# A change to a kernel

A Trainium2 kernel in Tile. Each change is traced through the code before it is run; then its result is given, and at the end why.

## The inputs

From the reference program:

~~~python
D_MODEL = 1024
BATCH = 1
SEQ = 2048
DEPTH = 1
DEC_BATCH = 8
DEC_SEQ = 4
PAST_LEN = 512
PAGE_SIZE = 128
MIX_WIDTH = D_MODEL
DIFF_WIDTH = MIX_WIDTH // 2
RET_WIDTH = MIX_WIDTH - DIFF_WIDTH
DIFF_V_DIM = 128
N_DIFF_HEADS = DIFF_WIDTH // DIFF_V_DIM
DIFF_QK_DIM = DIFF_V_DIM // 2
ROT_DIM = DIFF_QK_DIM // 4
ROPE_THETA = 500000.0
RET_V_DIM = 128
N_RET_HEADS = RET_WIDTH // RET_V_DIM
RET_QK_DIM = RET_V_DIM // 2
RET_THETA = 10000.0
RET_CHUNK = 128
Q_BLOCK = 128
D_FF = -(-8 * D_MODEL // (3 * 256)) * 256
NORM_EPS = 1e-6
SUBLN_EPS = 1e-5
SPLIT_SIZES = (
    N_DIFF_HEADS * 2 * DIFF_QK_DIM,
    N_DIFF_HEADS * 2 * DIFF_QK_DIM,
    N_DIFF_HEADS * DIFF_V_DIM,
    N_RET_HEADS * RET_QK_DIM,
    N_RET_HEADS * RET_QK_DIM,
    N_RET_HEADS * RET_V_DIM,
    RET_WIDTH,
)
IN_WIDTH = sum(SPLIT_SIZES)
SPLIT_POINTS = tuple(int(s) for s in np.cumsum(SPLIT_SIZES)[:-1])
kernel_name = 'hymba_diffattn_retnet_step'
_drawn_inputs = setup_inputs
def setup_inputs(seed: int = 0) -> dict:
    key = jax.random.key(seed)
    ks = jax.random.split(key, 16)
    n_pages = PAST_LEN // PAGE_SIZE
    n_used = DEC_BATCH * n_pages
    n_phys = n_used + max(1, n_used // 4)
    def normal(k, shape, scale):
        return jax.random.normal(k, shape, jnp.float32) * scale
    page_table = jax.random.permutation(ks[0], n_phys)[:n_used].reshape(DEC_BATCH, n_pages).astype(jnp.int32)
    return {
        'x_prompt': normal(ks[1], (BATCH, SEQ, D_MODEL), 1.0),
        'x_sample': normal(ks[2], (DEC_BATCH, DEC_SEQ, D_MODEL), 1.0),
        'cache_diff_k': normal(ks[3], (DEPTH, n_phys, PAGE_SIZE, N_DIFF_HEADS, 2, DIFF_QK_DIM), 1.0),
        'cache_diff_v': normal(ks[4], (DEPTH, n_phys, PAGE_SIZE, N_DIFF_HEADS, DIFF_V_DIM), 1.0),
        'state_ret': normal(ks[5], (DEPTH, DEC_BATCH, N_RET_HEADS, RET_QK_DIM, RET_V_DIM), 0.5),
        'page_table': page_table,
        'norm_mix_g': 1.0 + normal(ks[6], (DEPTH, D_MODEL), 0.02),
        'w_in': normal(ks[7], (DEPTH, D_MODEL, IN_WIDTH), D_MODEL ** -0.5),
        'diff_lambda': normal(ks[8], (DEPTH, 4, DIFF_QK_DIM), 0.1),
        'diff_subln_g': 1.0 + normal(ks[9], (DEPTH, DIFF_V_DIM), 0.02),
        'w_out': normal(ks[10], (DEPTH, MIX_WIDTH, D_MODEL), MIX_WIDTH ** -0.5),
        'norm_ffn_g': 1.0 + normal(ks[11], (DEPTH, D_MODEL), 0.02),
        'w_ffn_in': normal(ks[12], (DEPTH, D_MODEL, 2 * D_FF), D_MODEL ** -0.5),
        'w_ffn_out': normal(ks[13], (DEPTH, D_FF, D_MODEL), D_FF ** -0.5),
        'norm_final_g': 1.0 + normal(ks[14], (D_MODEL,), 0.02),
    }
def setup_inputs(seed=0):
    import zlib
    import numpy as np
    out = dict(_drawn_inputs(seed))
    spreads = {}
    factors = {'diff_subln_g': 4.954, 'norm_ffn_g': 4.475, 'norm_final_g': 2.864}
    for name, (base, spread) in spreads.items():
        noise = np.random.default_rng([zlib.crc32(name.encode()), seed]).standard_normal(out[name].shape)
        drawn = base * np.exp(spread * noise) if base else spread * noise
        out[name] = __import__('jax').numpy.asarray(drawn.astype(out[name].dtype))
    for name, factor in factors.items():
        out[name] = (out[name] * factor).astype(out[name].dtype)
    return out
~~~

## The kernel

This version passes the check below. Parts that the changes do not touch are left out, as marked.

~~~python
import math
from contextlib import ExitStack
from itertools import chain
import numpy as np
import concourse.bacc as bacc
import concourse.bass as bass
import concourse.tile as tile
from concourse import mybir
from concourse.bass_utils import run_bass_kernel_spmd
F32 = mybir.dt.float32
F32R = mybir.dt.float32r
BF16 = mybir.dt.bfloat16
# ... lines 13 to 15 left out
AX = mybir.AxisListType
PSUM = bass.MemoryType.PSUM
DRAM = bass.MemoryType.DRAM
P = 128
S = 2048
DB = 8
DT = 4
NS = DB * DT
T = S + NS
D = 1024
KT = D // P
NQ = S // P
NH = 4
DFF = 2816
NF = DFF // P
PAST = 512
NPG = PAST // P
EPS = 1e-6
SUB_EPS = 1e-5
LAM_INIT = 0.8 - 0.6 * math.exp(-0.3 * 0)
QK_SCALE = 0.125
def bc(ap, axis, shape):
    return ap.unsqueeze(axis).broadcast_to(shape)
class Step:
    def __init__(self, nc, tc, a):
        self.nc, self.tc, self.a = nc, tc, a
    def run(self):
        tc = self.tc
        with (
            tc.tile_pool(name="dram", bufs=1, space=DRAM) as dram,
            tc.tile_pool(name="const", bufs=1) as const,
        ):
            self.qk_d = [dram.tile([2, NH, 2, 2, 64, 512], F32R, name=f"qk_d{g}") for g in range(4)]
            self.cat_d = dram.tile([T, D], F32, name="cat_d")
            self.v_d = dram.tile([S, NH * P], F32, name="v_d")
            self.x2_d = dram.tile([T, D], F32, name="x2_d")
# ... lines 52 to 61 stand in the diff
            self.gate_s = kp.tile([NS, 512], F32, name="gate_s")
            self.rv_s = kp.tile([NS, 512], F32, name="rv_s")
            self.projection()
            self.mixer(keep)
            self.ffn()
    def constants(self, pool):
        nc, a = self.nc, self.a
        def load(name, shape, dt=F32):
            t = pool.tile(shape, dt, name=name)
            nc.gpsimd.dma_start(t, a[name])
            return t
        self.ident = load("ident", [P, P])
        self.identb = load("identb", [P, P], BF16)
# ... lines 75 to 92 stand in the diff
    def rsqrt_mean(self, out, ss, n, eps, eng=None):
        nc = self.nc
        w = out.shape[-1]
        (eng or nc.vector).tensor_scalar(out, ss, 1.0 / n, eps, ALU.mult, ALU.add)
        nc.gpsimd.tensor_tensor(out, out, self.half[: out.shape[0], :w], ALU.pow)
    def split(self, hi, lo, src):
        nc = self.nc
        nc.scalar.copy(hi, src)
        nc.vector.tensor_tensor(lo, src, hi.bitcast(F32), ALU.subtract)
    def rope(self, out, x, t, m, off, width, units):
        nc, rp = self.nc, self.rope_t
        hw = width // 2
        tmp = self.rows.tile([P, units, width], F32, tag="rtmp", name="rtmp", bufs=1)
        cos = rp[:m, t, off : off + width]
        sin = rp[:m, t, off + width : off + 2 * width]
        nc.vector.tensor_tensor(
            tmp[:m, :, :hw], x[:, :, hw:width], bc(sin[:, :hw], 1, [m, units, hw]), ALU.mult
        )
        nc.vector.tensor_tensor(
            tmp[:m, :, hw:], x[:, :, :hw], bc(sin[:, hw:], 1, [m, units, hw]), ALU.mult
        )
        nc.vector.tensor_tensor(
            out[:, :, :width], x[:, :, :width], bc(cos, 1, [m, units, width]), ALU.mult
        )
        nc.vector.tensor_tensor(out[:, :, :width], out[:, :, :width], tmp[:m], ALU.add)
    def projection(self):
        nc, tc, a = self.nc, self.tc, self.a
        order = (1, 2, 0, 3, 5, 4)
        with (
            tc.tile_pool(reuse_waits="tile", name="pa", bufs=1) as pa,
            tc.tile_pool(reuse_waits="tile", name="px", bufs=1) as px,
            tc.tile_pool(reuse_waits="tile", name="pw", bufs=1) as pw,
            tc.tile_pool(reuse_waits="tile", name="rows", bufs=2) as rows,
            tc.tile_pool(reuse_waits="tile", name="early", bufs=2, side="right") as early,
            tc.tile_pool(reuse_waits="tile", name="ps", bufs=1, space=PSUM) as ps,
        ):
            self.rows, self.ps, self.early = rows, ps, early
# ... lines 130 to 138 left out
            for g in range(4):
                tiles = [4 * g + i for i in range(4)] + ([NQ] if g == 0 else [])
# ... lines 141 to 149 left out
                for kp in range(KT // 2):
# ... lines 151 to 154 left out
                    for j in range(2):
                        gk = gmix[:, 2 * kp + j : 2 * kp + j + 1]
                        nc.scalar.activation(h[:, j], xr[:, j], AF.Copy, scale=gk)
                        nc.vector.scalar_tensor_tensor(
                            l[:, j], xr[:, j], gk, h[:, j].bitcast(F32), ALU.mult, ALU.subtract
                        )
                    xh.append(h)
                    xl.append(l)
                    load_w(order[0], kp)
                if g == 0:
# ... lines 165 to 167 left out
                    nc.vector.tensor_tensor(xsr, xsr, bc(gmix, 2, [P, KT, NS]), ALU.mult)
# ... lines 169 to 172 left out
                for i, t in enumerate(tiles):
# ... lines 174 to 179 left out
                n = len(tiles)
                self.rsqrt_mean(rstd[:, :n], ss[:, :n], D, EPS)
                nc.vector.tensor_scalar(rstd8[:, :n], rstd[:, :n], QK_SCALE, None, ALU.mult)
                rqk, gate = {}, {}
                for bi, b in enumerate(order):
# ... lines 185 to 187 left out
                    for i, t in enumerate(tiles):
                        m = NS if t == NQ else P
                        z = ps.tile([P, 512], F32, tag="z", name="z", bufs=3)
# ... lines 191 to 228 left out
    def fold(self, pool, z, n):
# ... lines 230 to 232 left out
        nc.vector.tensor_tensor(zs, z[:NS, :n], zs, ALU.add)
        return zs
    def put_qk(self, b, t, m, z, scale):
        nc, a, rows, ps = self.nc, self.a, self.rows, self.ps
# ... lines 237 to 243 left out
        tp = ps.tile([P, NH, P], F32, tag="tp", name="tp", bufs=2)
# ... lines 245 to 255 left out
        if j == 3:
            for sp, src in ((0, self.qk_hi), (1, self.qk_lo)):
                for mp in range(2):
                    nc.gpsimd.dma_start(
                        self.qk_d[t // 4][b, :, mp, sp].rearrange("h d t -> d h t"),
                        src[64 * mp : 64 * mp + 64],
                    )
    def rope_in_place(self, x, t, m):
# ... lines 264 to 266 left out
        nc.vector.tensor_tensor(tmp[:m, :, :8], x[:, :, 8:16], bc(sin[:, :8], 1, [m, 8, 8]), ALU.mult)
        nc.vector.tensor_tensor(tmp[:m, :, 8:], x[:, :, :8], bc(sin[:, 8:], 1, [m, 8, 8]), ALU.mult)
        nc.vector.tensor_tensor(x[:, :, :16], x[:, :, :16], bc(cos, 1, [m, 8, 16]), ALU.mult)
        nc.vector.tensor_tensor(x[:, :, :16], x[:, :, :16], tmp[:m], ALU.add)
    def put_v(self, t, m, z, scale):
        nc, a = self.nc, self.a
        if t == NQ:
            nc.scalar.activation(self.vs, z[:m], AF.Copy, scale=scale)
            nc.sync.dma_start(a["v_sample"], self.vs)
# ... lines 276 to 280 left out
    def gated_out(self, m, o, gt, dst):
# ... lines 282 to 287 left out
        cat = rows.tile([P, 512], F32, tag="rcat", name="rcat", bufs=2)
        for h in range(NH):
            c = slice(P * h, P * h + P)
            nc.vector.scalar_tensor_tensor(
                cat[:m, c], o[:m, h, :], ss[:m, h : h + 1], gt[:m, c], ALU.mult, ALU.mult
            )
        nc.sync.dma_start(dst, cat[:m])
    def retention(self, t, rot, gt, rv):
        nc, a, rows, ps = self.nc, self.a, self.rows, self.ps
        flat = rot.rearrange("p u d -> p (u d)")
        tp = ps.tile([P, 4, P], F32, tag="tp", name="tp", bufs=2)
# ... lines 299 to 302 left out
        sm = rows.tile([P, NH, P], F32, tag="sm", name="sm", bufs=2)
        ops = []
        for e in range(2):
            r = slice(64 * e, 64 * e + 64)
            sp = ps.tile([P, 2, P], F32, tag="r", name="sp", bufs=3)
            for j in range(2):
                nc.tensor.matmul(sp[:, j, :], rt[r, 2 + j, :], rt[r, j, :], start=True, stop=True)
            nc.vector.tensor_tensor(sm[:, e::2, :], sp, self.rmask[:, e::2, :], ALU.mult)
        for e in range(2):
            r = slice(64 * e, 64 * e + 64)
            op = ps.tile([P, 2, P], F32, tag="r", name="op", bufs=3)
            for j in range(2):
                h = 2 * j + e
                nc.tensor.matmul(
                    op[:, j, :], sm[:, h, :], rv[:, P * h : P * h + P], start=True, stop=self.state is None
# ... lines 318 to 320 left out
            ops.append(op)
        kd = rows.tile([P, NH, 64], F32, tag="kd", name="kd", bufs=2)
        nc.vector.tensor_tensor(kd, rot[:, 4:, :], bc(self.rdec[:, 4:8], 2, [P, NH, 64]), ALU.mult)
        up = ps.tile([P, 2, P], F32, tag="r", name="up", bufs=3)
# ... lines 325 to 327 left out
        st = rows.tile([P, 2, P], F32, tag="state", name="state", bufs=2)
        for j in range(2):
            if self.state is None:
                nc.vector.tensor_copy(st[:, j, :], up[:, j, :])
            else:
                nc.vector.scalar_tensor_tensor(
                    st[:, j, :], self.state[:, j, :], self.rdec[:, 8 + j : 9 + j], up[:, j, :], ALU.mult, ALU.add
                )
        self.state = st
        if t == NQ - 1:
            nc.sync.dma_start(a["ret_prompt"].rearrange("(j p) e -> p j e", p=P), st)
        o = rows.tile([P, NH, P], F32, tag="ro", name="ro", bufs=2)
        for e in range(2):
            nc.vector.tensor_tensor(
                o[:, e::2, :], ops[e], bc(self.rdec[:, e:4:2], 2, [P, 2, P]), ALU.mult
            )
        self.gated_out(P, o, gt, self.cat_d[P * t : P * t + P, 512:])
    def sample_retention(self, pool, ps):
# ... lines 346 to 362 left out
        tp = ps.tile([P, 8, NS], F32, tag="t", name="stp")
# ... lines 364 to 368 left out
        sp = ps.tile([NS, NH, NS], F32, tag="t", name="ssp")
        for h in range(NH):
            nc.tensor.matmul(sp[:, h, :], rt[:64, 4 + h, :], rt[:64, h, :], start=True, stop=True)
        sm = pool.tile([NS, NH, NS], F32, name="ssm")
        nc.vector.tensor_tensor(sm, sp, smask, ALU.mult)
        qm = pool.tile([P, NH, 4, NS], F32, name="sqm")
        for h in range(NH):
            nc.vector.tensor_tensor(qm[:, h], bm, bc(rt[:, h, :], 1, [P, 4, NS]), ALU.mult)
        yield -1.7
        op = ps.tile([NS, NH, P], F32, tag="z", name="sop")
        for h in range(NH):
            nc.tensor.matmul(op[:, h, :], sm[:, h, :], rv[:m, P * h : P * h + P], start=True, stop=False)
# ... lines 381 to 384 left out
        nc.vector.tensor_tensor(o[:m], op, bc(sdec[:, 0:4], 2, [m, NH, P]), ALU.mult)
# ... lines 386 to 388 left out
        nc.vector.tensor_tensor(
# ... lines 390 to 392 left out
            ALU.mult,
        )
        for j in range(4):
            km = pool.tile([NS, NH, 2, 64], F32, tag="skm", name="skm", bufs=1)
            for c in range(2):
                nc.vector.tensor_scalar(
                    km[:, :, c, :], kd[:, :, c, :], bmr[:, 2 * j + c : 2 * j + c + 1], None, ALU.mult
                )
            up = ps.tile([P, NH, P], F32, tag="z", name="sup")
# ... lines 402 to 409 left out
            for h in range(NH):
                nc.vector.scalar_tensor_tensor(
                    sr[:, j, h, :], sr[:, j, h, :], float(self.gamma[h] ** DT), up[:, h, :], ALU.mult, ALU.add
# ... lines 413 to 415 left out
    def decode(self, dc, ps):
        nc, a = self.nc, self.a
        pt = dc.tile([P, DB * NPG], I32, name="pt")
        nc.sync.dma_start(pt, a["pages"].partition_broadcast(P))
# ... lines 420 to 423 left out
        nc.vector.tensor_scalar(ptf, ptf, float(P), piota, ALU.mult, ALU.add)
# ... lines 425 to 433 left out
        nc.vector.scalar_tensor_tensor(coef, dsel[:, 1:2], self.neglam, dsel[:, 0:1], ALU.mult, ALU.add)
# ... lines 435 to 452 left out
        for half in range(2):
            bs = slice(4 * half, 4 * half + 4)
            sn = ps.tile([P, 512], F32, tag="t", name="dsn")
# ... lines 456 to 463 left out
            sm = dc.tile([P, NS], F32, tag="dsm", name="dsm", bufs=1)
            nc.vector.tensor_tensor(sm, sn[:, :NS], dmask[:, half, :], ALU.add)
            sp = ps.tile([P, NPG, P], F32, tag="z", name="dsp")
# ... lines 467 to 478 left out
            mx = dc.tile([P, 2], F32, tag="dmx", name="dmx", bufs=1)
            nc.vector.tensor_reduce(mx[:, 0:1], sp, AX.XY, ALU.max, negate=True)
            nc.vector.tensor_reduce(mx[:, 1:2], sm, AX.X, ALU.max, negate=True)
            yield -0.1
            mn = dc.tile([P, 1], F32, tag="dmn", name="dmn", bufs=1)
            nc.vector.tensor_tensor(mn, mx[:, 0:1], mx[:, 1:2], ALU.min)
            pr = dc.tile([P, PAST + NS], F32, tag="dpr", name="dpr", bufs=1)
            sums = dc.tile([P, 2], F32, tag="dsum", name="dsum", bufs=1)
            nc.scalar.activation(
                pr[:, :PAST], sp.rearrange("p g t -> p (g t)"), AF.Exp, bias=mn, accum_out=sums[:, 0:1]
            )
            nc.scalar.activation(pr[:, PAST:], sm, AF.Exp, bias=mn, accum_out=sums[:, 1:2])
            yield -0.1
            k = dc.tile([P, 1], F32, tag="dk", name="dk", bufs=1)
            nc.vector.tensor_tensor(k, sums[:, 0:1], sums[:, 1:2], ALU.add)
            nc.vector.reciprocal(k, k)
            nc.vector.tensor_tensor(k, k, coef, ALU.mult)
            nc.vector.tensor_scalar(pr, pr, k, None, ALU.mult)
            yield -0.1
            at = dc.tile([P, NPG, P], F32, tag="dat", name="dat", bufs=1)
            atn = dc.tile([NS, P], F32, tag="datn", name="datn", bufs=1)
            tp = ps.tile([P, NPG, P], F32, tag="t", name="dtp")
            for j in range(NPG):
                nc.tensor.matmul(tp[:, j, :], pr[:, P * j : P * j + P], comb, start=True, stop=True)
            tn = ps.tile([NS, P], F32, tag="t", name="dtn")
            nc.tensor.matmul(tn, pr[:, PAST:], comb, start=True, stop=True)
            nc.scalar.copy(at, tp)
            nc.vector.tensor_copy(atn, tn)
            yield -0.1
            op = ps.tile([P, NH, P], F32, tag="z", name="dop")
            nc.tensor.matmul(op.rearrange("p h e -> p (h e)"), atn, self.vs, start=True, stop=False)
            for i in range(4):
                r = slice(32 * i, 32 * i + 32)
                for j in range(NPG):
                    vg = page("vcache", 4 * half + i, j)
                    nc.tensor.matmul(
                        op[r].rearrange("p h e -> p (h e)"), at[:, j, r], vg, start=False, stop=j == NPG - 1
# ... lines 516 to 518 left out
            nc.vector.tensor_scalar(od, op[:, 0, :], dsel[:, 2:3], None, ALU.mult)
            for h in range(1, NH):
                nc.vector.scalar_tensor_tensor(od, op[:, h, :], dsel[:, 2 + h : 3 + h], od, ALU.mult, ALU.add)
            ss = dc.tile([P, 1], F32, tag="dss", name="dss", bufs=1)
            junk = dc.tile([P, P], F32, tag="djunk", name="djunk", bufs=1)
            nc.scalar.activation(junk, od, AF.Square, accum_out=ss)
            yield -0.1
            self.rsqrt_mean(ss, ss, P, SUB_EPS, nc.gpsimd)
            yield -0.1
            oc = dc.tile([P, P], F32, tag="doc", name="doc", bufs=2)
            nc.vector.scalar_tensor_tensor(oc, od, ss, self.gsub, ALU.mult, ALU.mult)
            for i in range(4):
                t0 = S + DT * (4 * half + i)
                for h in range(NH):
                    nc.sync.dma_start(
                        self.cat_d[t0 : t0 + DT, P * h : P * h + P],
                        oc[32 * i + DT * h : 32 * i + DT * h + DT, :],
                    )
            yield -0.1
# ... lines 538 to 551 stand in the diff
                    fill = _Fill(chain(self.sample_retention(sret, tag), self.decode(sret, tag)))
                    self.attend(0, 8, fill, 72.0, 2)
# ... lines 554 to 573 stand in the diff
        def keys(c):
            k = aq.tile([P, 2, 512], F32R, tag="kst", name="kst", bufs=8)
            nc.gpsimd.dma_start(
                k, self.qk_d[c][1, h].rearrange("m s d t -> (s d) m t")
            )
            ks.append(k)
            v = self.av.tile([P, 4, P], F32, tag="vv", name="vv", bufs=6)
            nc.sync.dma_start(
                v, self.v_d.rearrange("(n p) c -> p n c", p=P)[:, 4 * c : 4 * c + 4, P * h : P * h + P]
            )
            vs.append(v)
        keys(0)
        for u in range((hi - lo) // 2):
            q = self.av.tile([P, 4, 256], F32R, tag="qd", name="qd", bufs=3)
            t0 = P * lo + 256 * u
            for s in range(2):
                nc.gpsimd.dma_start(
                    q[64 * s : 64 * s + 64],
                    self.qk_d[t0 // 512][0, h].rearrange("m c d t -> d (m c) t")[:, :, t0 % 512 : t0 % 512 + 256],
                )
            qs.append(q)
            if u == 1:
                for c in range(1, hi // 4):
                    keys(c)
        return ks, vs, qs
    def attend(self, lo, hi, fill, cost, lag=0):
        units = [(h, i) for h in range(NH) for i in range(lo, hi)]
        nxt = self.load_head(lo, hi, 0)
        for n, (h, i) in enumerate(units):
            if i == lo:
                head = nxt
                if h + 1 < NH:
                    nxt = self.load_head(lo, hi, h + 1)
            st = {"i": i, "h": h, "q": (i - lo) // 2, "head": head, "p": [], "mx": []}
            st["sum"] = self.aw.tile([P, 4], F32, tag="sum", name="sum", bufs=4)
            for mp in range(2):
                self.scores(st, mp)
# ... lines 611 to 628 stand in the diff
        self.parts += [(st, 0, cut)] + ([(st, cut, nb)] if cut < nb else [])
    def flush(self):
# ... lines 631 to 641 stand in the diff
        ks, _, qs = st["head"]
        q = qs[st["q"]]
        nk = P * (i + 1)
        sl = slice(P * (i % 2), P * (i % 2) + P)
        nch = (nk + 1023) // 1024
        mx = aw.tile([P, 2], F32, tag="mx", name="mx", bufs=4)
        chunks = []
        for c in range(nch):
            w = min(1024, nk - 1024 * c)
            sp = ps.tile([P, 1024], F32, tag="s", name="sp", bufs=2)
            for o in range(0, w, 512):
                n = min(512, w - o)
                nn = 256 if n == 128 else n
                k = ks[2 * c + o // 512][:, mp, :nn]
                last = c == nch - 1 and o + 512 >= w
                nc.tensor.matmul(sp[:, o : o + nn], q[:, 2 * mp, sl], k, start=True, stop=False)
                if last:
                    nc.tensor.matmul(sp[:, w - P : w], self.identb, self.maskb, start=False, stop=False)
                nc.tensor.matmul(sp[:, o : o + nn], q[:, 2 * mp + 1, sl], k, start=False, stop=True)
            nc.vector.tensor_reduce(mx[:, c : c + 1], sp[:, :w], AX.X, ALU.max, negate=True)
            chunks.append((sp, w))
        mn = mx[:, 0:1]
        if nch > 1:
            mn = aw.tile([P, 1], F32, tag="mn", name="mn", bufs=4)
            nc.vector.tensor_tensor(mn, mx[:, 0:1], mx[:, 1:2], ALU.min)
        st["mx"] = (chunks, mn)
    def exps(self, st, mp):
        nc, aw = self.nc, self.aw
        chunks, mn = st["mx"]
        ptiles = []
        for c, (sp, w) in enumerate(chunks):
            p = aw.tile([P, 1024], F32, tag=f"p{mp}", name=f"p{mp}", bufs=(5, 3)[mp])
            nc.scalar.activation(
                p[:, :w], sp[:, :w], AF.Exp, bias=mn, accum_out=st["sum"][:, 2 * c + mp : 2 * c + mp + 1]
            )
            ptiles.append((p, w))
        st["p"].append(ptiles)
    def combine(self, st):
        nc, aw = self.nc, self.aw
        nk = P * (st["i"] + 1)
        s4 = st["sum"]
        sm = s4[:, 0:2]
        if nk > 1024:
            nc.vector.tensor_tensor(sm, sm, s4[:, 2:4], ALU.add)
        r = aw.tile([P, 2], F32, tag="rs", name="rs", bufs=3)
        nc.vector.reciprocal(r, sm)
        c = aw.tile([P, 1], F32, tag="cs", name="cs", bufs=3)
        nc.vector.scalar_tensor_tensor(c, sm[:, 0:1], r[:, 1:2], self.neglam, ALU.mult, ALU.mult)
        for (p0, w), (p1, _) in zip(*st["p"]):
            nc.vector.scalar_tensor_tensor(p0[:, :w], p1[:, :w], c, p0[:, :w], ALU.mult, ALU.add)
        st["r"] = r
    def turns(self, st, lo, hi):
        nc, aw = self.nc, self.aw
        pt, ats = st["p"][0], []
        for b0 in range(lo, hi, 4):
            nb = min(4, hi - b0)
            tp = self.psc.tile([P, 4, P], F32, tag="t", name="atp", bufs=2)
# ... lines 699 to 705 stand in the diff
    def values(self, st, lo, hi, ats):
        vs = st["head"][1]
        if lo == 0:
            st["o"] = self.psa.tile([P, P], F32, tag="o", name="op", bufs=1)
        for b in range(lo, hi):
            self.nc.tensor.matmul(
                st["o"],
                ats[(b - lo) // 4][:, (b - lo) % 4, :],
                vs[b // 4][:, b % 4, :],
                start=b == 0,
                stop=b == st["i"],
            )
        if hi == st["i"] + 1 and hi > lo:
            self.finish(st)
# ... lines 720 to 726 stand in the diff
        nc, a = self.nc, self.a
        self.gf = cw.tile([P, D], F32, name="gf")
        nc.sync.dma_start(self.gf, a["gffn"].partition_broadcast(P))
        self.woh, self.wol = [], []
        for k in range(KT):
            wr = cr.tile([P, D], F32, tag="cat", name="wor", bufs=2)
            nc.sync.dma_start(wr, a["w_out"][:, k, :])
            h = cw.tile([P, D], F32R, name=f"woh{k}")
            l = cw.tile([P, D], F32R, name=f"wol{k}")
            yield -0.1
            self.split(h, l, wr)
            self.woh.append(h)
            self.wol.append(l)
    def turn(self, ps, src, m, q, hi, lo):
        nc = self.nc
        tp = ps.tile([P, 4, P], F32, tag="t", name="ctp", bufs=2)
        for j in range(4):
# ... lines 744 to 750 stand in the diff
        tiles = list(tiles)
        def load(t):
            m = NS if t == NQ else P
            cat = cr.tile([P, D], F32, tag="cat", name="cat", bufs=2)
            nc.sync.dma_start(cat[:m], self.cat_d[P * t : P * t + m, :])
            x = cr.tile([P, D], F32, tag="xres", name="xres", bufs=2)
            nc.sync.dma_start(x[:m], a["xr"][P * t : P * t + m, :])
            loaded[t] = (cat, x)
        def prepare(t):
            m = NS if t == NQ else P
            if t == NQ:
                both = cr.tile([P, KT, 2, NS], F32R, tag="chi", name="both_s", bufs=bufs)
                hi, lo = both[:, :, 0], both[:, :, 1]
            else:
                both = None
                hi = cr.tile([P, KT, P], F32R, tag="chi", name="chi", bufs=bufs)
                lo = cr.tile([P, KT, P], F32R, tag="clo", name="clo", bufs=bufs)
            for q in range(2):
                self.turn(ps, loaded[t][0], m, q, hi, lo)
            turned[t] = (both, hi, lo)
        def finish(t, xn):
            m = NS if t == NQ else P
            hi = cr.tile([P, KT, P], F32R, tag="xhi", name="xhi", bufs=1)
            lo = cr.tile([P, KT, P], F32R, tag="xlo", name="xlo", bufs=1)
            for q in range(2):
                self.turn(ps, xn, m, q, hi, lo)
            g = min(t // 4, 3)
            c = P * t - 512 * g
            for s, src in ((0, hi), (1, lo)):
                nc.gpsimd.dma_start(self.x2t_d[g][s, :, :, c : c + m], src[:, :, :m])
        def norm(t):
            cat = loaded[t][0]
            ss = cr.tile([P, NH], F32, tag="nss", name="nss", bufs=2)
            junk = cr.tile([P, P], F32, tag="njunk", name="njunk", bufs=1)
# ... lines 785 to 789 left out
            def scale():
                for h in range(NH):
                    c = slice(P * h, P * h + P)
                    nc.vector.scalar_tensor_tensor(
                        cat[:, c], cat[:, c], ss[:, h : h + 1], self.gsub, ALU.mult, ALU.mult
# ... lines 795 to 797 left out
            self.then.append(square)
            if bufs > 1:
                self.flush()
            return scale
        def stats(t, x):
            m = NS if t == NQ else P
            nc.gpsimd.dma_start(self.x2_d[P * t : P * t + m, :], x[:m])
            ss = cr.tile([P, 1], F32, tag="css", name="css", bufs=2)
            xn = cr.tile([P, D], F32, tag="xn", name="xn", bufs=1)
# ... lines 807 to 809 left out
            def scale():
                nc.vector.scalar_tensor_tensor(xn[:m], x[:m], ss[:m], self.gf[:m], ALU.mult, ALU.mult)
                return t, xn
            self.then.append(square)
            if bufs > 1:
                self.flush()
            return scale
        load(tiles[0])
        scale = norm(tiles[0])
        yield -0.1
        yield -0.1
        if scale:
            scale()
        prepare(tiles[0])
        yield -1.0
        for idx, t in enumerate(tiles):
            m = NS if t == NQ else P
            mm = 2 * NS if t == NQ else P
            more = tiles[idx + 1] if idx + 1 < len(tiles) else None
            if more is not None:
                load(more)
# ... lines 831 to 837 stand in the diff
                    if t == NQ:
                        lhs = both[:, k].rearrange("p c q -> p (c q)")
                        nc.tensor.matmul(z[:mm], lhs, wh, start=k == 0, stop=False)
                        nc.tensor.matmul(z[:mm], lhs, wl, start=False, stop=k == KT - 1)
                    else:
                        nc.tensor.matmul(z, hi[:, k], wh, start=k == 0, stop=False)
                        nc.tensor.matmul(z, lo[:, k], wh, start=False, stop=False)
                        nc.tensor.matmul(z, hi[:, k], wl, start=False, stop=k == KT - 1)
                    if more is not None and k == 3:
                        if n == 0:
                            scale = norm(more)
                        elif scale:
                            scale()
                    if n == 0 and k == 1 and after:
                        after = after()
                    if n == 0 and k == 5 and after:
                        finish(*after)
# ... lines 855 to 860 left out
                nc.vector.tensor_tensor(x[:m, c], z[:m], x[:m, c], ALU.add)
                if t == NQ:
                    nc.vector.tensor_tensor(x[:m, c], z[m:mm], x[:m, c], ALU.add)
                if n == 0:
                    yield 0.67
                elif more is not None and bufs > 1:
                    prepare(more)
            after = stats(t, x)
            if more is not None and bufs == 1:
                prepare(more)
            yield -1.7
        yield -0.1
        after = after()
        yield -0.1
        finish(*after)
        yield -1.0
    def ffn(self):
        tc = self.tc
# ... lines 879 to 887 stand in the diff
                    self.ffn_out(g, fo, hts)
    def ffn_in(self, g):
        nc, a, fx, fw, ps = self.nc, self.a, self.fx, self.fw, self.psf
        t0 = 512 * g
        nt = T - t0 if g == 3 else 512
        cut = [(0, 512)] if nt == 512 else [(0, nt // 2), (nt // 2, nt)]
        xs = [[], []]
        for kp in range(4):
            for s in range(2):
                x = fx.tile([P, 2, 544], F32R, tag=f"fx{s}{kp}", name=f"fx{s}{kp}", bufs=1)
                nc.gpsimd.dma_start(x[:, :, :nt], self.x2t_d[g][s, :, 2 * kp : 2 * kp + 2, :])
                xs[s].append(x)
        hts = []
        for f in range(NF):
            gu = []
            for s in range(2):
                wr = fw.tile([P, KT, P], F32, tag="fwr", name="fwr", bufs=3)
                nc.sync.dma_start(wr, a["w_ffn_in"][f, s])
                wh = fw.tile([P, KT, P], F32R, tag="fwh", name="fwh", bufs=3)
                wl = fw.tile([P, KT, P], F32R, tag="fwl", name="fwl", bufs=3)
                self.split(wh, wl, wr)
                pss = [ps.tile([P, 512], F32, tag="ps", name="fps") for _ in cut]
                for k in range(KT):
                    xh, xl, j = xs[0][k // 2], xs[1][k // 2], k % 2
                    for w, x, first, last in (
                        (wh, xh, k == 0, False),
                        (wh, xl, False, False),
                        (wl, xh, False, k == KT - 1),
                    ):
# ... lines 917 to 923 stand in the diff
                nc.vector.tensor_tensor(ht[:, c0:c1], up[:, : c1 - c0], sg[:, : c1 - c0], ALU.mult)
            hts.append(ht)
        return hts
    def ffn_out(self, g, fo, hts):
        nc, a, ps = self.nc, self.a, self.psf
        t0 = 512 * g
        sample = g == 3
        gfin = fo.tile([P, D], F32, name="gfin")
        nc.sync.dma_start(gfin, a["gfin"].partition_broadcast(P))
        tiles = [(i, P) for i in range(4)] + ([(4, NS)] if sample else [])
        x3 = []
        for i, m in tiles:
            x = fo.tile([P, D], F32, tag="x3", name="x3", bufs=5)
            nc.sync.dma_start(x[:m], self.x2_d[t0 + P * i : t0 + P * i + m, :])
            x3.append(x)
        for n in range(2):
            c = slice(512 * n, 512 * n + 512)
            outs = [ps.tile([P, 512], F32, tag="ps", name="fps") for _ in tiles]
            for f in range(NF):
# ... lines 943 to 953 left out
                for o, (i, m) in zip(outs, tiles):
# ... lines 955 to 963 left out
            for o, x, (i, m) in zip(outs, x3, tiles):
                nc.vector.tensor_tensor(x[:m, c], o[:m], x[:m, c], ALU.add)
                if m == NS:
                    nc.vector.tensor_tensor(x[:m, c], o[m : 2 * m], x[:m, c], ALU.add)
        for x, (i, m) in zip(x3, tiles):
# ... lines 969 to 972 left out
            nc.vector.scalar_tensor_tensor(y[:m], x[:m], ss[:m], gfin[:m], ALU.mult, ALU.mult)
            r0 = t0 + P * i
            dst = a["y_sample"] if r0 == S else a["y_prompt"][r0 : r0 + m, :]
            nc.sync.dma_start(dst, y[:m])
class _Fill:
    def __init__(self, gen):
        self.gen, self.credit = gen, 0.0
    def slot(self, budget):
        self.credit = min(self.credit + budget, 2.0 * budget)
        while self.credit > 0:
            cost = next(self.gen, None)
            if cost is None:
                return
            self.credit -= abs(cost)
            if cost < 0:
                return
    def finish(self, flush):
        for _ in self.gen:
            flush()
        flush()
class _Tag:
    def __init__(self, pool, bufs):
        self.pool, self.bufs = pool, bufs
    def tile(self, shape, dt, tag, name):
        return self.pool.tile(shape, dt, tag=tag, name=name, bufs=self.bufs[tag])
# ... lines 998 to 1053 left out
def kernel(**inputs):
# ... lines 1055 to 1068 left out
    arrays["lamb"] = v["diff_lambda"][0]
# ... lines 1070 to 1114 left out
~~~

## The check

Each version is built for the chip and then run in the instruction-level simulator with its race detector on. The run must end, and the outputs must be finite and agree with the reference within bounds. A version can fail by a data race, a semaphore race, a deadlock, NaN or inf, wrong values, a read of memory that it has not written, or a refusal by the build. The simulator fills memory that was never written with NaN and refuses most reads of bytes that still belong to an earlier tile. Tile gives a tile its slot at its first write; tiles of one tag take their slots in the order in which the code first writes them, while other ready work may be reordered; a deadlock over slots is found when the kernel is built.

## Change 1, to the kernel above

~~~diff
--- before.py
+++ after.py
@@ -52,10 +52,10 @@
             self.x2t_d = [
                 dram.tile([2, P, KT, 512 + (NS if g == 3 else 0)], F32R, name=f"x2t_d{g}") for g in range(4)
             ]
-            self.constants(const)
             self.qs_t = const.tile([P, NH, NS], F32, name="qs_t")
             self.ks_t = const.tile([P, NH, NS], F32, name="ks_t")
             self.vs = const.tile([NS, NH * P], F32, name="vs")
+            self.constants(const)
             keep = tc.tile_pool(name="keep", bufs=1)
             kp = keep.__enter__()
             self.rot_s = kp.tile([NS, 8, 64], F32, name="rot_s")
@@ -75,18 +75,18 @@
         self.maskb = load("maskb", [P, P], BF16)
         self.half = pool.tile([P, 8], F32, name="half")
         nc.vector.memset(self.half, -0.5)
-        lamb = pool.tile([P, 4, 64], F32, name="lamb")
-        nc.gpsimd.dma_start(lamb, a["lamb"].partition_broadcast(P))
-        pr = pool.tile([P, 2, 64], F32, name="lampr")
-        for j in range(2):
-            nc.vector.tensor_tensor(pr[:, j], lamb[:, 2 * j], lamb[:, 2 * j + 1], ALU.mult)
-        sm = pool.tile([P, 2], F32, name="lamsm")
-        nc.vector.tensor_reduce(sm, pr, AX.X, ALU.add)
-        ex = pool.tile([P, 2], F32, name="lamex")
-        nc.scalar.activation(ex, sm, AF.Exp)
         self.neglam = pool.tile([P, 1], F32, name="neglam")
-        nc.vector.tensor_tensor(self.neglam, ex[:, 1:2], ex[:, 0:1], ALU.subtract)
-        nc.vector.tensor_scalar(self.neglam, self.neglam, LAM_INIT, None, ALU.subtract)
+        with self.tc.tile_pool(reuse_waits="tile", name="lam", bufs=1) as lam:
+            lamb = lam.tile([P, 4, 64], F32, name="lamb")
+            nc.gpsimd.dma_start(lamb, a["lamb"].partition_broadcast(P))
+            for j in range(2):
+                nc.vector.tensor_tensor(lamb[:, j], lamb[:, 2 * j], lamb[:, 2 * j + 1], ALU.mult)
+            sm = lam.tile([P, 2], F32, name="lamsm")
+            nc.vector.tensor_reduce(sm, lamb[:, 0:2], AX.X, ALU.add)
+            ex = lam.tile([P, 2], F32, name="lamex")
+            nc.scalar.activation(ex, sm, AF.Exp)
+            nc.vector.tensor_tensor(self.neglam, ex[:, 1:2], ex[:, 0:1], ALU.subtract)
+            nc.vector.tensor_scalar(self.neglam, self.neglam, LAM_INIT, None, ALU.subtract)
         self.gsub = pool.tile([P, P], F32, name="gsub")
         nc.gpsimd.dma_start(self.gsub, a["gsub"].partition_broadcast(P))
         nc.vector.tensor_scalar(self.gsub, self.gsub, 1.0 - LAM_INIT, None, ALU.mult)
@@ -538,14 +538,14 @@
     def mixer(self, keep):
         tc = self.tc
         ordered = {mybir.EngineType.PE, mybir.EngineType.Activation, mybir.EngineType.DVE}
-        with ExitStack() as left, ExitStack() as right, ExitStack() as crs:
+        with ExitStack() as left, ExitStack() as right:
             psc = left.enter_context(tc.tile_pool(reuse_waits="tile", name="psc", bufs=2, space=PSUM))
             for key, space in (("av", None), ("aq", None), ("aw", None), ("psa", PSUM)):
                 kw = {"space": space} if space else {}
                 pool = tc.tile_pool(reuse_waits="tile", name=key, bufs=2, side="right", **kw)
                 setattr(self, key, right.enter_context(pool))
             self.psc = psc
-            self.parts, self.prev, self.then = [], None, []
+            self.parts, self.ready, self.prev, self.then = [], [], None, []
             with tc.manual_schedule(engines=ordered):
                 with tc.tile_pool(reuse_waits="tile", name="sret", bufs=1) as sret:
                     tag = _Tag(psc, {"z": 1, "t": 2})
@@ -554,20 +554,16 @@
                     fill.finish(self.flush)
                 keep.__exit__(None, None, None)
                 cw = left.enter_context(tc.tile_pool(reuse_waits="tile", name="cw", bufs=1))
-                cr = crs.enter_context(tc.tile_pool(reuse_waits="tile", name="cr", bufs=1))
+                cr = left.enter_context(tc.tile_pool(reuse_waits="tile", name="cr", bufs=1))
                 fill = _Fill(chain(self.load_w_out(cw, cr), self.out_rows(cr, psc, [NQ, 0, 1, 2, 3, 4], 1)))
                 self.attend(8, 12, fill, 72.0)
                 fill = _Fill(chain(fill.gen, self.out_rows(cr, psc, range(5, 12), 1)))
                 self.attend(12, 16, fill, 90.0)
-                self.drain()
+                self.drain(fill)
                 fill.finish(self.flush)
             right.close()
-            crs.close()
-            with (
-                tc.tile_pool(reuse_waits="tile", name="ct", bufs=1) as ct,
-                tc.tile_pool(reuse_waits="tile", name="pst", bufs=1, space=PSUM, side="right") as pst,
-            ):
-                _Fill(self.out_rows(ct, pst, range(12, 16), 2)).finish(self.flush)
+            with tc.tile_pool(reuse_waits="tile", name="pst", bufs=1, space=PSUM, side="right") as pst:
+                _Fill(self.out_rows(cr, psc, range(12, 16), 1, pst)).finish(self.flush)
     def load_head(self, lo, hi, h):
         nc, aq = self.nc, self.aq
         ks, vs, qs = [], [], []
@@ -611,18 +607,24 @@
                 if mp == 0 and self.prev:
                     self.combine(self.prev)
                 if len(self.parts) > lag + 2:
-                    part = self.parts.pop(0)
-                    self.values(*part, self.turns(*part))
-                part = self.parts.pop(0) if len(self.parts) > lag else None
-                ats = self.turns(*part) if part else None
-                fill.slot(cost / (2 * len(units)))
+                    self.turn_part()
+                if len(self.parts) > lag:
+                    self.turn_part()
                 self.exps(st, mp)
-                self.flush()
+                self.value_parts()
                 if mp == 0 and self.prev:
                     self.push(self.prev)
-                if part:
-                    self.values(*part, ats)
+                fill.slot(cost / (2 * len(units)))
+                self.flush()
             self.prev = st
+    def turn_part(self):
+        if len(self.ready) > 1:
+            self.values(*self.ready.pop(0))
+        part = self.parts.pop(0)
+        self.ready.append((*part, self.turns(*part)))
+    def value_parts(self, keep=1):
+        while len(self.ready) > keep:
+            self.values(*self.ready.pop(0))
     def push(self, st):
         nb = st["i"] + 1
         cut = min(nb, (nb + 7) // 8 * 4)
@@ -631,11 +633,17 @@
         todo, self.then = self.then, []
         for f in todo:
             f()
-    def drain(self):
+    def drain(self, fill):
         self.combine(self.prev)
         self.push(self.prev)
-        for part in self.parts:
-            self.values(*part, self.turns(*part))
+        while self.parts:
+            fill.slot(1.0)
+            self.flush()
+            self.turn_part()
+            self.value_parts()
+        fill.slot(1.0)
+        self.flush()
+        self.value_parts(0)
     def scores(self, st, mp):
         nc, aw, ps = self.nc, self.aw, self.psa
         i = st["i"]
@@ -699,7 +707,7 @@
             for j in range(nb):
                 b = b0 + j
                 nc.tensor.transpose(tp[:, j, :], pt[b // 8][0][:, P * (b % 8) : P * (b % 8) + P], self.ident)
-            at = aw.tile([P, 4, P], F32, tag="at", name="at", bufs=3)
+            at = aw.tile([P, 4, P], F32, tag="at", name="at", bufs=4)
             nc.scalar.copy(at[:, :nb], tp[:, :nb])
             ats.append(at)
         return ats
@@ -720,7 +728,7 @@
     def finish(self, st):
         nc, aw = self.nc, self.aw
         h, i = st["h"], st["i"]
-        o = aw.tile([P, P], F32, tag="os", name="os", bufs=4)
+        o = aw.tile([P, P], F32, tag="os", name="os", bufs=3)
         nc.scalar.activation(o, st["o"], AF.Copy, scale=st["r"][:, 0:1])
         nc.scalar.dma_start(self.cat_d[P * i : P * i + P, P * h : P * h + P], o)
     def load_w_out(self, cw, cr):
@@ -744,7 +752,7 @@
             c = P * (4 * q + j)
             nc.tensor.transpose(tp[:, j, :m], src[:m, c : c + P], self.ident[:m, :m])
         self.split(hi[:, 4 * q : 4 * q + 4, :m], lo[:, 4 * q : 4 * q + 4, :m], tp[:, :, :m])
-    def out_rows(self, cr, ps, tiles, bufs):
+    def out_rows(self, cr, ps, tiles, bufs, zps=None):
         nc, a = self.nc, self.a
         loaded, turned = {}, {}
         after = None
@@ -831,7 +839,7 @@
             both, hi, lo = turned.pop(t)
             x = loaded.pop(t)[1]
             for n in range(2):
-                z = ps.tile([P, 512], F32, tag="z", name="cz", bufs=2 * bufs - 1)
+                z = (zps or ps).tile([P, 512], F32, tag="z", name="cz", bufs=3 if zps else 1)
                 c = slice(512 * n, 512 * n + 512)
                 for k in range(KT):
                     wh, wl = self.woh[k][:, c], self.wol[k][:, c]
@@ -879,9 +887,10 @@
         with (
             tc.tile_pool(reuse_waits="tile", name="fw", bufs=2, side="right") as fw,
             tc.tile_pool(reuse_waits="tile", name="fx", bufs=1, side="right") as fx,
+            tc.tile_pool(reuse_waits="tile", name="fh", bufs=1, side="right") as fh,
             tc.tile_pool(reuse_waits="tile", name="psf", bufs=8, space=PSUM) as ps,
         ):
-            self.fx, self.fw, self.psf = fx, fw, ps
+            self.fx, self.fh, self.fw, self.psf = fx, fh, fw, ps
             for g in range(4):
                 hts = self.ffn_in(g)
                 with tc.tile_pool(reuse_waits="tile", name="fo", bufs=2) as fo:
@@ -917,7 +926,7 @@
                         for pt, (c0, c1) in zip(pss, cut):
                             nc.tensor.matmul(pt[:, : c1 - c0], w[:, k], x[:, j, c0:c1], start=first, stop=last)
                 gu.append(pss)
-            ht = fx.tile([P, 544], F32, tag=f"ht{f}", name=f"ht{f}", bufs=1)
+            ht = self.fh.tile([P, 544], F32, tag=f"ht{f}", name=f"ht{f}", bufs=1)
             for gp, up, (c0, c1) in zip(gu[0], gu[1], cut):
                 sg = fw.tile([P, 512], F32, tag="sg", name="sg", bufs=2)
                 nc.scalar.activation(sg[:, : c1 - c0], gp[:, : c1 - c0], AF.Silu)
~~~

### Trace

1. The hunks in order.
 - `self.constants(const)` now follows the tiles `qs_t`, `ks_t`, `vs`.
 - The lambda scratch moves to a short pool `lam`, and the products go in place into `lamb[:, 0:2]`.
 - `mixer`: `cr` joins the `left` stack, `self.ready` is new, `drain` takes `fill`, and the tail keeps `cr` and `psc` and adds PSUM pool `pst`.
 - `attend`: `turn_part` and `value_parts` put one more queue between transposes and value matmuls, and `fill.slot` moves after them.
 - `drain` empties both queues with filler slots.
 - Tag `at` goes from 3 to 4 bufs, tag `os` from 4 to 3.
 - `out_rows` takes `zps`, and tag `z` gets 3 bufs in `pst`, else 1.
 - `ht{f}` moves from `fx` to a new pool `fh`.

2. Lambda: does the in-place product destroy an operand? Trip j=0 writes `lamb[:, 0]` from entries 0 and 1. Trip j=1 writes `lamb[:, 1]` from entries 2 and 3. Entry 1 was read in trip 0, and both are tracked VectorE accesses to one tile. The reduce over `lamb[:, 0:2]` gives the same [P, 2] sums. `neglam` belongs to `const` and is written before `lam` closes. This closes on correct values.

3. PSUM. During `attend`, `psa` holds `s` at 2 × 4 KiB (4 banks) and `o` (1 bank). `psc` holds `z` 1 and `t` 2. That makes 8. In the tail `right.close()` has removed `psa`, so `psc` 3 plus `pst` 3 is 6. A matmul output of 512 fp32 fills one bank, as the Trainium skill's PSUM page allows. Closed.

4. The `at` tag. A part holds at most 8 blocks, so 2 tiles (for `nb` = 16, `cut` = 8). `turn_part` runs `values` first if two parts are ready, so at most 2 + 2 = 4 tiles live, and `bufs=4` covers that. FIFO order of `ready` also keeps the single `o` bank with one unit from `start` to `finish`. Closed.

5. Which other tile lives until `finish`? `nc.scalar.activation(o, st["o"], AF.Copy, scale=st["r"][:, 0:1])` reads `st["r"]`. It is created in `combine` by `r = aw.tile([P, 2], F32, tag="rs", name="rs", bufs=3)`, with first write `nc.vector.reciprocal(r, sm)`. The diff does not alter this count, while `finish` now comes later. Question: are three slots still enough?

6. By hand for `self.attend(0, 8, fill, 72.0, 2)`, lag 2, head 0. Units 0 to 3 have `nb` 1 to 4 and `cut = min(nb, 4)`, so one part each.
 - Unit 0: no `prev`, nothing queued.
 - Unit 1, mp 0: `combine` writes r0. `push` gives parts [P0]. mp 1: length 1, no turn.
 - Unit 2, mp 0: r1 is written, parts [P0, P1]. mp 1: no turn.
 - Unit 3, mp 0: r2 is written. Length 2 is not above 2. `push` gives [P0, P1, P2]. mp 1: length 3 > 2, so `turn_part` moves P0, and `ready` is [P0]. `value_parts` with `keep=1` tests 1 > 1, false. P0 is not valued.
 - Unit 4, mp 0: `combine` for unit 3 writes r3. The three `rs` slots hold r0, r1, r2. `finish` of unit 0, a reader of r0, is not yet emitted. Parts are [P1, P2] before the push, so no turn happens.
 - Unit 4, mp 1: parts [P1, P2, P3], so P1 is turned, and `ready` is [P0, P1]. After `exps(st, 1)`, `value_parts` values P0 and emits `finish`, which reads r0.

 So r3 needs a fourth slot. Before the change, unit 3 mp 1 ended with `self.values(*part, ats)` for P0, so r0 was released before unit 4 and three slots were exactly enough.

7. Can the scheduler move unit 0's `finish` ahead of r3's write? `manual_schedule(engines=ordered)` names PE, Activation and DVE as kept in code order.
 - DVE: `reciprocal` for r3 (unit 4, mp 0), then the `tensor_reduce` of `scores(st, 1)` for unit 4.
 - ACT: `exps(st, 1)` of unit 4, then `finish` of unit 0.
 - The `reciprocal` waits for r0's slot, hence for that `finish`. The `finish` stands on ACT behind `exps(st, 1)`. Those exps need `mn`, the output of the mp 1 reduce. That reduce stands on DVE behind the `reciprocal`.

 The cycle is closed. No data value or filler credit enters it: filler slots can add instructions but call neither `values` nor `finish`. A slot taken at first write does not help, since that first write is the `reciprocal` itself.

8. Could the slots be freed otherwise? `st["r"]` is the only name for that tile, only `combine` makes `rs` tiles, and `values` calls `finish` only at `hi == st["i"] + 1`. For P0 that is `hi` = 1, in the single `values` call at unit 4 mp 1. Nothing earlier reads r0 last.

9. The same test on neighbours. `sum` (4 bufs) is last read in `combine`, one unit later, so it is unaffected. `cs` ends within `combine`. `p0` tiles end at the transposes, whose timing is unchanged: the same number of `turns` runs before each `exps`. With lag 0 and two parts per unit, r of unit k lives from k+1 mp 0 to k+2 mp 1, two at a time, so the later `attend` calls would fit. The fault is in the lag-2 call. `os` is written and stored inside `finish`, so 3 bufs only shorten its overlap.

10. Remaining places, briefly. Rows for `out_rows` read `cat_d` after their `finish` in code order: tile 4 of head 3 is valued before the next fill reaches it, and tiles 12 to 15 load only after `drain` ends with `value_parts(0)`. In the tail, `zps` is passed and `bufs` is 1, so `prepare(more)` comes after `stats`. `ht` tiles are written and read under `self.fh`, set before the loop. SBUF totals cannot be formed from the printed lines, and the growth in `aw` is 2048 − 512 bytes per partition.

11. Weighing: the values are right, and PSUM and the `at` count hold. The `rs` tag needs four live tiles with three slots at unit 4 of the first `attend`, on engines with fixed order. This is certain on every schedule and is met while the kernel is built. The forecast is a slot deadlock on `rs`.

Verdict before the run: it deadlocks (chance of passing: 4 in 100).

### Result

The version deadlocked.

~~~text
DeadlockException: Deadlock detected!
Tile vv_6157 (needed by I-6158, InstDMACopy from kernel.py::577) is waiting for a slot of tag 'vv' (without tag= or offset=, a tile's tag is its name) of pool 'av' (bufs=6); all of that tag's slots are held by vv_5134, vv_5144, vv_5154, vv_5164, vv_5667, vv_5677.
Tile wor_7347 (needed by I-7348, InstDMACopy from kernel.py::741) is waiting for a slot of tag 'cat' of pool 'cr' (bufs=2); all of that tag's slots are held by wor_7255, wor_7303.
Tile xres_8003 (needed by I-8004, InstDMACopy from kernel.py::765) is waiting for a slot of tag 'xres' (without tag= or offset=, a tile's tag is its name) of pool 'cr' (bufs=2); all of that tag's slots are held by xres_7635, xres_7775.
Tile kst_7171 (needed by I-7172, InstDMACopy from kernel.py::572) is waiting for a slot of tag 'kst' (without tag= or offset=, a tile's tag is its name) of pool 'aq' (bufs=8); all of that tag's slots are held by kst_5132, kst_5142, kst_5152, kst_5162, kst_5665, kst_5675, kst_6155, kst_6165.
Tile qd_5159 (needed by I-5160, InstDMACopy from kernel.py::586) is waiting for a slot of tag 'qd' (without tag= or offset=, a tile's tag is its name) of pool 'av' (bufs=3); all of that tag's slots are held by qd_5146, qd_5149, qd_5156.
Tile rs_5367 (needed by I-5368, InstReciprocal from kernel.py::695) is waiting for a slot of tag 'rs' (without tag= or offset=, a tile's tag is its name) of pool 'aw' (bufs=3); all of that tag's slots are held by rs_5232, rs_5270, rs_5313.
If the tiles on a line above must be live at the same time, raise bufs= for their tag or give some of them another tag.
  line 1109, in kernel: with tile.TileContext(nc, schedule_with_timeline_sim=True) as tc:
~~~

## Trying a fix

Step 6 found this fault, and step 7 its cycle. `rs_5367`, first written by `InstReciprocal` I-5368, is r3; the holders `rs_5232`, `rs_5270`, `rs_5313` are r0, r1, r2. Tag `rs` of pool `aw` has 3 bufs; the later `finish` requires four.

~~~diff
--- before.py
+++ after.py
@@ -692,5 +692,5 @@
         if nk > 1024:
             nc.vector.tensor_tensor(sm, sm, s4[:, 2:4], ALU.add)
-        r = aw.tile([P, 2], F32, tag="rs", name="rs", bufs=3)
+        r = aw.tile([P, 2], F32, tag="rs", name="rs", bufs=4)
         nc.vector.reciprocal(r, sm)
         c = aw.tile([P, 1], F32, tag="cs", name="cs", bufs=3)
~~~

Four slots let r3 be written while r0 to r2 wait. Continuing the lag-2 count over head boundaries gives at most four live tiles, again four at units 3 and 4 of the next head; the lag-0 calls start with three and settle at two. The waits on `vv`, `kst` and `qd` look like consequences. A small slot is added to `aw`, whose space total is not printed, and a second hidden fault remains possible. Chance of passing: 86 in 100.

The patched version passed the check.

The pass confirms that four `rs` slots carry all three `attend` calls and that the waits on `vv`, `kst`, `qd`, `cat` and `xres` went with the one on `rs`; the patched version was not run on a chip. Of the two lag-0 calls only the first starts with three live `rs` tiles, carried over from the lag-2 call; the second starts with two. It cures the fault for the check. Nothing of the change is given up, only one more small slot in `aw` is spent, and the printed code shows no other tag to mend.

## Why change 1 failed

The deciding rule, a new tile waits until a slot of its tag is free, comes from the message. It becomes a deadlock here because the release of the slot stands on ACT behind exps whose input comes from a reduce, and that reduce stands on DVE behind the waiting write; both engines keep code order.

Before the change, `self.values(*part, ats)` closed the same mp pass in which the part was turned. At unit 3 mp 1 it emitted unit 0's `finish` and released the first slot before unit 4.

On a chip. The build stops while the instructions are being ordered, so no program exists and nothing reaches a chip.

The trace in hindsight. The cause was right. Steps 5 to 7 decided it: four `rs` tiles against three slots, closed by the fixed engine order. Step 10 holds for tile 4 of head 3: traced through the printed `attend`, its last part is valued at mp 1 of unit 7 of that head, still in the first call, so its `finish` is emitted before the next fill starts. Only parts of units 5 to 7 of that head carry into the second call, and `out_rows` does not load those tiles before the third. The patched version passed, so the SBUF totals fit, and the tail and the new drain hold in the check as well.

To carry over. When a change delays the last reader of a rotating tile, recount live tiles for every tag that it reads, including small ones such as `rs` whose `bufs` the diff leaves alone, at every lag in use and across the calls.
